# A change to a kernel

A Trainium2 kernel in Tile for eight cores. Each change is traced through the code before it is run; then its result is given, and at the end why.

## The inputs

From the reference program:

~~~python
D_MODEL = 1024
BATCH = 1
SEQ = 256
DEPTH = 1
PLE_DIM = 256
EPS = 1e-6
GDN_HEADS = 8
GDN_DK = 128
GDN_DV = 128
GDN_CONV = 4
GDN_CHUNK = 64
GDN_QK = GDN_HEADS * GDN_DK
GDN_V = GDN_HEADS * GDN_DV
FOX_HEADS = 16
FOX_HD = 64
FOX_W = FOX_HEADS * FOX_HD
FOX_QBLOCK = 128
N_EXPERTS = 64
TOP_K = 8
D_EXPERT = 256
D_SHARED = 256
ROUTED_SCALE = 2.5
MOE_TOKEN_BLOCK = 128
IN_SPLITS = (2 * GDN_QK + GDN_V, GDN_V, GDN_HEADS, GDN_HEADS, 3 * FOX_W, FOX_HEADS, 2 * D_MODEL)
D_IN = 2 * GDN_QK + 2 * GDN_V + 2 * GDN_HEADS + 3 * FOX_W + FOX_HEADS + 2 * D_MODEL
kernel_name = 'hybrid_gdn_fox_moe_block'
_drawn_inputs = setup_float32
def setup_float32(seed: int = 0) -> dict:
    key = jax.random.key(0)
    ks = jax.random.split(key, 32)
    f32 = jnp.float32
    L = DEPTH
    def nrm(k, shape, fan_in):
        return jax.random.normal(k, shape, f32) * (fan_in ** -0.5)
    def gain(k, shape):
        return 1.0 + 0.05 * jax.random.normal(k, shape, f32)
    dt = jnp.exp(jax.random.uniform(ks[5], (L, GDN_HEADS), f32, math.log(1e-3), math.log(0.1)))
    return {
        'x': jax.random.normal(ks[0], (BATCH, SEQ, D_MODEL), f32),
        'p': jax.random.normal(ks[1], (DEPTH, BATCH, SEQ, PLE_DIM), f32),
        'norm_mix': gain(ks[2], (L, D_MODEL)),
        'w_in': nrm(ks[3], (L, D_MODEL, D_IN), D_MODEL),
        'conv_w': nrm(ks[4], (L, GDN_CONV, 2 * GDN_QK + GDN_V), GDN_CONV),
        'a_log': jnp.log(jax.random.uniform(ks[6], (L, GDN_HEADS), f32, 1.0, 16.0)),
        'dt_bias': dt + jnp.log(-jnp.expm1(-dt)),
        'gdn_norm': gain(ks[7], (L, GDN_DV)),
        'fox_f_bias': 3.0 + 0.5 * jax.random.normal(ks[8], (L, FOX_HEADS), f32),
        'q_norm': gain(ks[9], (L, FOX_HD)),
        'k_norm': gain(ks[10], (L, FOX_HD)),
        'w_branch_gdn': nrm(ks[11], (L, GDN_V, D_MODEL), GDN_V),
        'w_branch_fox': nrm(ks[12], (L, FOX_W, D_MODEL), FOX_W),
        'w_out': nrm(ks[13], (L, D_MODEL, D_MODEL), D_MODEL),
        'norm_ffn': gain(ks[14], (L, D_MODEL)),
        'w_router': nrm(ks[15], (L, D_MODEL, N_EXPERTS), D_MODEL),
        'router_bias': 0.01 * jax.random.normal(ks[16], (L, N_EXPERTS), f32),
        'we_gate': nrm(ks[17], (L, N_EXPERTS, D_MODEL, D_EXPERT), D_MODEL),
        'we_up': nrm(ks[18], (L, N_EXPERTS, D_MODEL, D_EXPERT), D_MODEL),
        'we_down': nrm(ks[19], (L, N_EXPERTS, D_EXPERT, D_MODEL), D_EXPERT),
        'ws_gate': nrm(ks[20], (L, D_MODEL, D_SHARED), D_MODEL),
        'ws_up': nrm(ks[21], (L, D_MODEL, D_SHARED), D_MODEL),
        'ws_down': nrm(ks[22], (L, D_SHARED, D_MODEL), D_SHARED),
        'w_ple': nrm(ks[23], (L, PLE_DIM, D_MODEL), PLE_DIM),
        'ple_norm': gain(ks[24], (L, D_MODEL)),
        'ple_gate_norm': gain(ks[25], (L, D_MODEL)),
        'w_ple_gate': nrm(ks[26], (L, D_MODEL, D_MODEL), D_MODEL),
    }
def setup_float32(seed=0):
    import zlib
    import numpy as np
    out = dict(_drawn_inputs(seed))
    spreads = {}
    factors = {'ple_norm': 3.012, 'ple_gate_norm': 7.603}
    for name, (base, spread) in spreads.items():
        noise = np.random.default_rng([zlib.crc32(name.encode()), seed]).standard_normal(out[name].shape)
        drawn = base * np.exp(spread * noise) if base else spread * noise
        out[name] = jnp.asarray(drawn.astype(out[name].dtype))
    for name, factor in factors.items():
        out[name] = (out[name] * factor).astype(out[name].dtype)
    return out
def setup_inputs():
    return {k: jnp.asarray(v).astype(jnp.bfloat16) for k, v in setup_float32(0).items()}
~~~

## The kernel

This version passes the check below. Parts that the changes do not touch are left out, as marked.

~~~python
import contextlib
import math
import ml_dtypes
import numpy as np
from concourse import mybir, bass
ALU = mybir.AluOpType
AF = mybir.ActivationFunctionType
BF = mybir.dt.bfloat16
F32 = mybir.dt.float32
HF = mybir.dt.float16
C8 = ("core_a", "core_b", "hbm")
EPS = 1e-6
NEG = -60000.0
EL0, E1, E2 = 3, 2, 1
def input_shard_spec():
    col = (None, None, C8)
    return {
        "w_branch_gdn": col, "w_branch_fox": col, "w_out": col, "w_ple_gate": col, "w_ple": col,
        "we_gate": (None, C8, None, None), "we_up": (None, C8, None, None), "we_down": (None, C8, None, None),
        "ws_gate": (None, C8, None), "ws_up": (None, C8, None), "ws_down": (None, C8, None),
        "w_router": (None, C8, None),
        "a_log": (None, C8), "dt_bias": (None, C8), "fox_f_bias": (None, C8), "ple_norm": (None, C8),
    }
# ... lines 24 to 56 left out
def kernel(tc, ins, outs):
    nc = tc.nc
    V, P, S, T, Y = nc.vector, nc.gpsimd, nc.scalar, nc.tensor, nc.sync
    out = outs[0]
    G = [list(range(8))]
# ... lines 62 to 64 left out
    NC = cnp.shape[1]
    pid = Y.partition_id()
    pidv = V.partition_id()
    order = mybir.DependencyInfo(mybir.DependencyClass.NoSync, mybir.DependencyReason.DATA)
    hard = mybir.DependencyInfo(mybir.DependencyClass.Sync, mybir.DependencyReason.DATA)
    def after(a, b, kind=order):
        tc.add_manual_dep(getattr(a, "ins", a), getattr(b, "ins", b).name, kind, reason="order")
    phase = {"pre": None, "ops": []}
    def act(o, i, f, **kw):
        r = S.activation(o, i, f, **kw)
        if f in (AF.Exp, AF.Ln, AF.Tanh):
            if phase["pre"] is not None:
                after(r, phase["pre"])
            phase["ops"].append(r)
        return r
    def table(name):
        p_ = S.preload_act_table_set(name)
        for o in phase["ops"]:
            after(p_, o)
        phase["pre"], phase["ops"] = p_, []
    def mm(o, l, r, st=True, sp=True, skip=False):
        return T.matmul(o, lhsT=l, rhs=r, start=st, stop=sp, skip_group_check=True)
    with tc.sbuf_pool(name="cst", bufs=1) as cp, contextlib.ExitStack() as stk:
        wst = contextlib.ExitStack()
        wp = wst.enter_context(tc.sbuf_pool(name="wk", bufs=1))
        def ct(shape, dt, name):
            return cp.tile(shape, dt, name=name)
        def w_(shape, dt, name, tag=None, bufs=1):
            if tag is None:
                return wp.tile(shape, dt, name=name)
            return wp.tile(shape, dt, name=name, tag=tag, bufs=bufs)
        at = w_
        cst = ct([128, NC], HF, "cst")
        def K(name, a=0, b=None):
            o, n = coff[name]
            return cst[:, o + a:o + (n if b is None else b)]
        IDN = K("ident")
        nhalf = ct([128, 2], F32, "nhalf")
        V.memset(nhalf[:], -0.5)
        x = w_([128, 2, 1024], BF, "x")
        nA = coff["strict"][0]
        win = ins["w_in"][0]
        rowsl = bass.ds(pid * 128, 128)
        xab = w_([128, 32], BF, "xab")
        xrt = w_([128, 64], BF, "xrt")
        xs1 = w_([128, 8, 4], BF, "xs1")
        xsr = w_([128, 2, 256], BF, "xsr")
        xs2 = w_([128, 8, 128], BF, "xs2")
        rowsA = ct([8, 128], BF, "rowsA")
        rowsA2 = ct([12, 128], BF, "rowsA2")
        rowsB = ct([3, 128], BF, "rowsB")
        idb = ct([128, 128], BF, "idb")
        S.dma_start(out=idb[:], in_=idram[:])
        for t in range(2):
            (Y if t == 0 else S).dma_start(out=x[:, t, :], in_=ins["x"][0, t * 128:(t + 1) * 128, :])
        Y.dma_start(out=xab[:, 0:16], in_=win[rowsl, 4096:4112])
        Y.dma_start(out=xab[:, 16:32], in_=win[rowsl, 7184:7200])
        Y.dma_start(out=rowsA[0:8, :], in_=ins["norm_mix"][0].rearrange("(r c) -> r c", c=128))
        r0 = {"nm": ("A", 0), "cv0": ("A", 8), "gn": ("B", 0), "qn": ("B", 1), "kn": ("B", 2)}
        par = ct([128, 4], BF, "par")
        rbias = ct([128, 64], BF, "rbias")
        plen = ct([128, 128], BF, "plen")
        def wload(name, src, f=at):
            w = f([128, 8, 128], BF, name)
            Y.dma_start(out=w[:], in_=src.rearrange("(k p) c -> p k c", p=128))
            return w
        def win_load(name, off):
            return wload(name, win[:, bass.ds(pid * 128 + off, 128)])
# ... lines 133 to 151 left out
        for i, k_ in enumerate(("norm_ffn", "ple_gate_norm")):
            Y.dma_start(out=gownb[:, i:i + 1], in_=ins[k_][0, bass.ds(pid * 128, 128)].unsqueeze(1))
        wple = w_([128, 2, 128], BF, "wple")
        Y.dma_start(out=wple[:], in_=ins["w_ple"][0].rearrange("(k p) c -> p k c", p=128))
# ... lines 156 to 168 left out
        def eload(n, dep=None):
            for _ in range(n):
                if eloads:
                    d_, s_ = eloads.pop(0)
                    r_ = Y.dma_start(out=d_, in_=s_.rearrange("(k p) c -> p k c", p=128))
                    if dep is not None:
                        after(r_, dep, hard)
# ... lines 176 to 184 left out
        with tc.collective(replica_groups=G, shared_outs=[s[:] for s in shared], sems=10) as cc:
            def ag(i, dst, src, pat="R p f -> S p R f", **kw):
                cc.remote_dma_broadcast_einops(dst, src, remote_sem=cc.sems[i], **({"repeat": pat} if not kw else kw))
                return cc.wait_inc(cc.sems[i], 16, acquire=[dst])
            eload(EL0)
            xw = xr2
            def warm(n, dep, tag):
                p_ = ps(tag, (128, 512))
                for i in range(n):
                    after(mm(p_[:], IDN, cst[:, 0:512], i == 0, i == n - 1), dep, hard)
            with tc.psum_pool(name="psA", bufs=2) as pp:
# ... lines 196 to 199 left out
                def ps(tag, shape=(128, 512), dt=F32):
                    return pp.tile(list(shape), dt, tag=tag, name=tag, bufs=nb[tag])
                table("natural_log_exp_and_others")
                gcol = {"A": ct([128, 20], F32, "gcolA"), "B": ct([128, 3], F32, "gcolB")}
                def gc(name, k=0):
                    g_, o_ = r0[name]
                    return gcol[g_][:, o_ + k:o_ + k + 1]
                def rsq(dst, src, scale, name):
                    t_ = w_([128, 2], F32, name)
                    V.tensor_scalar(out=t_[:], in0=src, scalar1=scale, scalar2=EPS, op0=ALU.mult, op1=ALU.add)
                    P.tensor_tensor(out=dst, in0=t_[:], in1=nhalf[:], op=ALU.pow)
                ssq = w_([128, 2], F32, "ssq")
                rs1 = w_([128, 2], F32, "rs1")
# ... lines 213 to 226 left out
                HALF = (slice(0, 128), slice(128, 256))
                def dgcol(i):
                    return gc("cv0", 3 * (i % 4) + i // 4)
                def proj(w, tag="pj"):
                    p_ = ps(tag, (128, 256))
                    for k in range(8):
                        mm(p_[:], w[:, k, :], xnT[:, k, :], k == 0, k == 7)
                    return p_
                xps = {nm_: w_([128, 259], HF, f"xp{nm_}") for nm_ in "kqv"}
                def scaled(dst, p_):
                    V.tensor_tensor(out=dst, in0=p_, in1=rsB[:], op=ALU.mult)
                def dmy(n):
                    if "dm" not in st:
                        st["dm"] = ps("aux", (128, 512))
                    for i in range(n):
                        mm(st["dm"][:, 0:256], zero[:, 0:128], zero[:, 0:256], True, True)
                def convmm(nm_, ci, tag="pj"):
                    p_ = ps(tag, (128, 256))
                    for i in range(4):
                        mm(p_[:], dg[:, ci * 4 + i, :], xps[nm_][:, i:i + 256], i == 0, i == 3)
                    st["c", nm_] = p_
                    st["E", nm_] = w_([128, 256], F32, f"E{nm_}", "E", 3)
                    st["r", nm_] = w_([128, 256], HF, f"cv{nm_}")
                def s1(nm_, src):
                    act(st["E", nm_][:], src, AF.Exp, scale=-1.0)
                def s2(nm_):
                    V.tensor_scalar(out=st["E", nm_][:], in0=st["E", nm_][:], scalar1=1e18, scalar2=1.0, op0=ALU.min, op1=ALU.add)
                def s3(nm_):
                    act(st["E", nm_][:], st["E", nm_][:], AF.Ln)
                    act(st["E", nm_][:], st["E", nm_][:], AF.Exp, scale=-1.0)
                def s4(nm_):
                    V.tensor_tensor(out=st["r", nm_][:], in0=st["E", nm_][:], in1=st["c", nm_][:], op=ALU.mult)
                sq = {nm_: w_([128, 256], HF, f"sq{nm_}") for nm_ in "kq"}
                def sqr(nm_):
                    V.tensor_tensor(out=sq[nm_][:], in0=st["r", nm_][:], in1=st["r", nm_][:], op=ALU.mult)
                def tsum(dst, src):
                    for t in range(2):
                        mm(dst[:, t:t + 1], src[:, HALF[t]], K("ones", 0, 1))
                with tc.manual_schedule(engines={mybir.EngineType.PE, mybir.EngineType.DVE, mybir.EngineType.Activation, mybir.EngineType.Pool}):
                    def pdg(ci):
                        for i in range(4 * ci, 4 * ci + 4):
                            P.tensor_scalar(out=dg[:, i, :], in0=IDN, scalar1=dgcol(i), scalar2=None, op0=ALU.mult)
                    P.dma_start(out=par[:, 0:1], in_=ins["a_log"][0].partition_broadcast(128))
                    P.dma_start(out=par[:, 1:2], in_=ins["dt_bias"][0].partition_broadcast(128))
                    P.dma_start(out=par[:, 2:4], in_=ins["fox_f_bias"][0].partition_broadcast(128))
                    P.tensor_copy(xs1[:, :, 0:1], xab[:, 0:8].unsqueeze(2))
                    P.tensor_scalar(out=xs1[:, :, 1:2], in0=xab[:, 8:16].unsqueeze(2), scalar1=-1.0, scalar2=None, op0=ALU.mult)
                    P.tensor_scalar(out=xs1[:, :, 2:4], in0=xab[:, 16:32].rearrange("p (s h) -> p s h", h=2), scalar1=-1.0, scalar2=None, op0=ALU.mult)
                    cc.remote_dma_broadcast_einops(xr1[:], xs1[:], remote_sem=cc.sems[0], rearrange="R p S f -> S p R f")
# ... lines 276 to 281 left out
                    for nm_ in "kqv":
                        V.memset(xps[nm_][:, 0:3], 0.0)
                    act(cst[:, 0:128], idb[:], AF.Copy)
                    pts = [ps("gd", (128, 2, 256), BF) for k2 in range(3)]
                    pts.append(ps("aux", (128, 2, 256), BF))
# ... lines 287 to 295 left out
                    def xe(k, eng):
                        src, dst = pts[k // 2][:, k % 2, :], xnT[:, k, :]
                        if eng is V:
                            V.tensor_scalar(out=dst, in0=src, scalar1=gc("nm", k), scalar2=None, op0=ALU.mult)
                        else:
                            act(dst, src, AF.Copy, scale=gc("nm", k))
                    xe(0, V)
                    xe(2, S)
# ... lines 304 to 327 left out
                    for i, k in enumerate(ko):
                        mm(pkk[:, 0:256], wk[:, k, :], xnT[:, k, :], i == 0, i == 7)
                        if i == 3:
                            prs = ps("fx", (128, 256))
                            for t in range(2):
                                mm(prs[:, HALF[t]], rsh[:, t:t + 1].to_broadcast([128, 128]), IDN, True, False)
                                mm(prs[:, HALF[t]], rsl[:, t:t + 1].to_broadcast([128, 128]), IDN, False, True)
                    act(rsB[:], prs[:], AF.Copy)
                    for i in range(4, 8):
                        V.tensor_scalar(out=dg[:, i, :], in0=IDN, scalar1=dgcol(i), scalar2=None, op0=ALU.mult)
# ... lines 338 to 357 left out
                    for t in range(2):
                        V.scalar_tensor_tensor(out=u[:, t, :], in0=pab[:, t, :], scalar=rs1[:, t:t + 1], in1=bia[:], op0=ALU.mult, op1=ALU.add)
                    ua = w_([128, 2, 4], F32, "ua")
                    V.scalar_tensor_tensor(out=ua[:], in0=u[:], scalar=-1.0, in1=u[:], op0=ALU.mult, op1=ALU.max)
                    act(ua[:], ua[:], AF.Exp, scale=-1.0)
                    act(ua[:], ua[:], AF.Ln, bias=1.0)
# ... lines 364 to 374 left out
                    L = w_([128, 2, 4], F32, "L")
                    Lh = w_([128, 2, 4], HF, "Lh")
                    Ll = w_([128, 2, 4], HF, "Ll")
                    V.scalar_tensor_tensor(out=L[:], in0=u[:], scalar=0.0, in1=ua[:], op0=ALU.max, op1=ALU.add)
                    V.tensor_tensor(out=L[:], in0=L[:], in1=coe[:].unsqueeze(1).to_broadcast([128, 2, 4]), op=ALU.mult)
                    V.tensor_scalar(out=Lh[:], in0=L[:], scalar1=-200.0, scalar2=None, op0=ALU.max)
# ... lines 381 to 410 left out
                    W = w_([128, 5], F32, "W")
# ... lines 412 to 445 left out
                    def ev(t, dst, src):
                        return act(dst, src, AF.Copy) if t == 0 else V.tensor_copy(dst, src)
                    def hop(name, n, fn, pe=lambda: None, post=lambda: None):
                        r_ = []
                        pts = [ps("gd", (128, n, 128)) for _ in range(2)]
                        for t in range(2):
                            fn(t, pts[t])
                        pe()
                        for t in range(2):
                            d_ = w_([128, n, 128], HF, f"{name}{t}", f"hp{t}", 3)
                            ev(t, d_[:], pts[t][:])
                            r_.append(d_)
                        post()
                        return r_
# ... lines 460 to 477 left out
                    def part(key, w, a, b):
                        if a == 0:
                            st[key] = ps("pj", (128, 256))
                        for k in range(a, b):
                            mm(st[key][:], w[:, k, :], xnT[:, k, :], k == 0, k == 7)
                    def pe1():
                        part("fq", wfq, 0, 4)
# ... lines 485 to 497 left out
                    def pe2():
                        st["pcq"] = ps("tr", (128, 2))
                        tsum(st["pcq"], sq["q"])
                        part("fq", wfq, 4, 8)
                    def po2():
                        act(lnq[:], st["pcq"][:], AF.Ln, bias=128 * EPS, scale=128.0)
                        s3("v")
                        act(bet[:], L[:, :, 1], AF.Exp)
                    def pe3():
                        part("fk", wfk, 0, 4)
                    def po3():
                        scaled(fraw["q"][:], st["fq"][:])
                        V.scalar_tensor_tensor(out=rq[:], in0=lnq[:], scalar=-0.5, in1=csS[:, :, 0], op0=ALU.mult, op1=ALU.add)
                        V.tensor_copy(rqh[:], rq[:])
                        act(fsq2[:, 0, :], fraw["q"][:], AF.Square)
                    def pe4():
                        pt = ps("tr", (128, 3), BF)
                        T.transpose(pt[:], rowsB[:], idb[0:3, 0:3])
                        st["rb"] = pt
                        part("fk", wfk, 4, 8)
                    def po4():
                        s4("v")
                        V.tensor_tensor(out=rql[:], in0=rq[:], in1=rqh[:], op=ALU.subtract)
                        V.tensor_copy(gcol["B"][:], st["rb"][:])
                    def pe5():
                        p2 = ps("fx", (128, 2, 256))
                        st["bn"] = p2
                        mm(p2[:, 0, :], K("bones"), fsq2[:, 0, :])
                        pa = ps("aux", (128, 4, 128))
                        st["pa"] = pa
                        mm(pa[:, 0:2, :], IDN, K("causalT").unsqueeze(1).to_broadcast([128, 2, 128]), True, False)
                        for q_, (h_, l_) in enumerate(((rqh[:, 0:1], rql[:, 0:1]), (rqh[:, 1:2], rql[:, 1:2]), (Wh[:, 4:5], Wl[:, 4:5]), (rqh[:, 1:2], rql[:, 1:2]))):
                            mm(pa[:, q_, :], h_.to_broadcast([128, 128]), IDN, q_ > 1, False)
                            mm(pa[:, q_, :], l_.to_broadcast([128, 128]), IDN, False, q_ == 3)
                    def po5():
                        scaled(fraw["k"][:], st["fk"][:])
                        act(fsq2[:, 1, :], fraw["k"][:], AF.Square)
                    def pe6():
                        mm(st["bn"][:, 1, :], K("bones"), fsq2[:, 1, :])
                        part("z", wz, 0, 3)
                    def po6():
                        act(frr[:], st["bn"][:], AF.Ln, scale=1.0 / 64, bias=EPS)
                        V.tensor_scalar(out=qg8[:], in0=gc("qn"), scalar1=0.125, scalar2=None, op0=ALU.mult)
                    def pe7():
                        part("z", wz, 3, 8)
                    def po7():
                        act(frr[:], frr[:], AF.Exp, scale=-0.5)
                        V.scalar_tensor_tensor(out=fq["q"][:], in0=fraw["q"][:], scalar=qg8[:], in1=frr[:, 0, :], op0=ALU.mult, op1=ALU.mult)
                        act(eD[:, 2, :], st["pa"][:, 2, :], AF.Exp, bias=W[:, 3:4])
                        act(eD[:, 3, :], st["pa"][:, 3, :], AF.Exp, bias=W[:, 4:5])
                    def pe8():
                        pt = ps("tr", (128, 2, 128), HF)
                        vT = st["r", "v"]
                        for t in range(2):
                            T.transpose(pt[:, t, :], vT[:, HALF[t]], IDN)
                        st["vt"] = pt
                        score_pre(0)
                    def po8():
                        V.scalar_tensor_tensor(out=fq["k"][:], in0=fraw["k"][:], scalar=gc("kn"), in1=frr[:, 1, :], op0=ALU.mult, op1=ALU.mult)
                        scaled(zraw[:], st["z"][:])
                        for t in range(2):
                            act(eD[:, t, :], st["pa"][:, t, :], AF.Exp, bias=W[:, t:t + 1])
                        act(vb[:, 0, :], st["vt"][:, 0, :], AF.Copy, scale=bet[:, 0:1])
                    def pe9():
                        pq = ps("aux", (128, 4, 128))
                        st["pq"] = pq
                        mm(pq[:, 0, :], kT[:, HALF[1]], kT[:, HALF[0]])
                        mm(pq[:, 1, :], kT[:, HALF[0]], qT[:, HALF[1]])
                        for t in range(2):
                            mm(pq[:, 2 + t, :], kT[:, HALF[t]], qT[:, HALF[t]])
                        score(0)
                        score_pre(1)
                    def po9():
                        V.scalar_tensor_tensor(out=C1[:], in0=st["pq"][:, 0, :], scalar=-1.0, in1=eD[:, 2, :], op0=ALU.mult, op1=ALU.mult)
                        s1("z", zraw[:])
                        s2("z")
                        act(vb[:, 1, :], st["vt"][:, 1, :], AF.Copy, scale=bet[:, 1:2])
                    def score_pre(h):
                        psc = ps("pj", (128, 384))
                        st["psc", h] = psc
                        mm(psc[:], IDN, mf[:].rearrange("p a b -> p (a b)"), True, False)
                        for (a, t) in ((0, 0), (1, 0), (2, 1)):
                            for src in (nch, ncl):
                                mm(psc[:, a * 128:(a + 1) * 128], src[:, t, h:h + 1].to_broadcast([128, 128]), IDN, False, False, True)
                    def score(h):
                        hs = slice(64 * h, 64 * h + 64)
                        psc = st["psc", h]
                        mm(psc[:, 0:128], fq["q"][hs, 0:128], fq["k"][hs, 0:128], False, False, True)
                        mm(psc[:, 128:384], fq["q"][hs, 128:256], fq["k"][hs, 0:256], False, True, True)
                    def mxs(h):
                        psc = st["psc", h]
                        mx = w_([128, 2], F32, f"mx{h}")
                        V.tensor_reduce(out=mx[:, 0:1], in_=psc[:, 0:128], axis=mybir.AxisListType.X, op=ALU.max, negate=True)
                        V.tensor_reduce(out=mx[:, 1:2], in_=psc[:, 128:384], axis=mybir.AxisListType.X, op=ALU.max, negate=True)
                        st["mx", h] = mx
                    def soft_a(h):
                        psc, mx = st["psc", h], st["mx", h]
                        st["sm", h] = w_([128, 2], F32, f"sm{h}")
                        st["pe", h] = w_([128, 384], HF, f"pe{h}")
                        act(st["pe", h][:, 0:128], psc[:, 0:128], AF.Exp, bias=mx[:, 0:1], accum_out=st["sm", h][:, 0:1])
                    def soft_b(h):
                        psc, mx = st["psc", h], st["mx", h]
                        act(st["pe", h][:, 128:384], psc[:, 128:384], AF.Exp, bias=mx[:, 1:2], accum_out=st["sm", h][:, 1:2])
                    def norm(h):
                        rc = w_([128, 2], F32, f"rc{h}")
                        V.reciprocal(rc[:], st["sm", h][:])
                        pe = st["pe", h]
                        V.tensor_scalar(out=pe[:, 0:128], in0=pe[:, 0:128], scalar1=rc[:, 0:1], scalar2=None, op0=ALU.mult)
                        V.tensor_scalar(out=pe[:, 128:384], in0=pe[:, 128:384], scalar1=rc[:, 1:2], scalar2=None, op0=ALU.mult)
                    def ptr(h):
                        pt = ps("tr", (128, 384), HF)
                        for a in range(3):
                            T.transpose(pt[:, a * 128:(a + 1) * 128], st["pe", h][:, a * 128:(a + 1) * 128], IDN)
                        st["pt", h] = pt
                    def ptc(h):
                        pT = w_([128, 384], HF, f"pT{h}")
                        V.tensor_copy(pT[:], st["pt", h][:])
                        st["pT", h] = pT
                    def fout(h):
                        hs = slice(64 * h, 64 * h + 64)
                        if h == 0:
                            st["pof"] = ps("fx", (128, 256))
                        pof, pT = st["pof"], st["pT", h]
                        mm(pof[hs, 0:256], fv[:, 0, hs], pT[:, 0:256], True, False, True)
                        mm(pof[hs, 128:256], fv[:, 1, hs], pT[:, 256:384], False, True, True)
                    def pool_b():
                        P.dma_start(out=xsr[:, 0, :], in_=ins["ws_gate"][0])
                        P.dma_start(out=xsr[:, 1, :], in_=ins["ws_up"][0])
                        for g_ in range(2):
                            P.tensor_copy(xs2[:, :, 64 + 32 * g_:96 + 32 * g_], xsr[:, g_, :].rearrange("p (s f) -> p s f", s=8))
                        P.tensor_copy(xs2[:, :, 0:64], xrt[:].unsqueeze(1).to_broadcast([128, 8, 64]))
                        cc.remote_dma_broadcast_einops(xr2[:], xs2[:], remote_sem=cc.sems[1], rearrange="R p S f -> S p R f")
                        P.dma_start(out=rbias[:], in_=ins["router_bias"][0].partition_broadcast(128))
                        P.dma_start(out=plen[:], in_=ins["ple_norm"][0].partition_broadcast(128))
                        P.tensor_copy(iotx[:], K("iot").unsqueeze(2).to_broadcast([128, 64, 4]))
                    def b1(t, p_):
                        mm(p_[:, 0, :], nNt[:, t, :], nN[:, t, :])
                        mm(p_[:, 1, :], nN[:, t, :], nNt[:, t, :])
                    P1 = w_([128, 2, 128], HF, "P1")
                    for t in range(2):
                        P.tensor_tensor(out=P1[:, t, :], in0=nNt[:, t, :], in1=IDN, op=ALU.add)
                    N2 = hop("N2", 2, b1, pe1, po1)
                    def b2(t, p_):
                        mm(p_[:, 0, :], IDN, P1[:, t, :], True, False)
                        mm(p_[:, 1, :], IDN, IDN, False, False)
                        mm(p_[:, 0, :], N2[t][:, 0, :], P1[:, t, :], False, False)
                        mm(p_[:, 1, :], N2[t][:, 1, :], N2[t][:, 0, :], False, True)
                    XF = hop("XF", 2, b2, pe2, po2)
                    def b3(t, p_):
                        mm(p_[:, 0, :], XF[t][:, 0, :], XF[t][:, 1, :])
                        mm(p_[:, 1, :], XF[t][:, 1, :], XF[t][:, 0, :])
                    TT = hop("T8", 2, b3, pe3, po3)
                    fills = [(pe4, po4), (pe5, po5), (pe6, po6), (pe7, po7), (pe8, po8), (pe9, po9)]
                    for lv in range(2):
                        def c1(t, p_):
                            mm(p_[:, 0, :], TT[t][:, 1, :], nE[lv][:, t, :])
                            mm(p_[:, 1, :], nE[lv][:, t, :], TT[t][:, 1, :])
                        M_ = hop(f"M{lv}", 2, c1, *fills[3 * lv])
                        def c2(t, p_):
                            mm(p_[:, 0, :], IDN, TT[t][:, 0, :], True, False)
                            mm(p_[:, 1, :], IDN, IDN, False, False)
                            mm(p_[:, 0, :], M_[t][:, 1, :], TT[t][:, 0, :], False, False)
                            mm(p_[:, 1, :], M_[t][:, 0, :], M_[t][:, 1, :], False, True)
                        YF = hop(f"Y{lv}", 2, c2, *fills[3 * lv + 1])
                        last = lv == 1
                        def c3(t, p_):
                            if not last:
                                mm(p_[:, 0, :], YF[t][:, 1, :], YF[t][:, 0, :])
                            mm(p_[:, 0 if last else 1, :], YF[t][:, 0, :], YF[t][:, 1, :])
                        TT = hop(f"TT{lv}", 1 if last else 2, c3, *fills[3 * lv + 2])
# ... lines 668 to 678 left out
                    mm(pg_[:], C1[:], Tt[1])
                    act(u0[:], pu[:], AF.Copy)
                    mxs(0)
                    V.tensor_copy(Gt[:], pg_[:])
# ... lines 683 to 719 left out
                    for t in range(2):
                        act(fv[:, t, :], pv[:, t, :], AF.Copy, scale=rs1[:, t:t + 1])
                    table("exp_and_others")
                    norm(1)
# ... lines 724 to 769 left out
                    m2 = w_([128, 256], F32, "m2", "eQ")
                    V.scalar_tensor_tensor(out=m2[:], in0=tg[0], scalar=1.0, in1=pya[:, 0:256], op0=ALU.add, op1=ALU.mult)
                    pyf = ps("pj", (128, 256))
                    for k in range(8):
                        mm(pyf[:], wbf[:, k, :], ofA[:, k, :], k == 0, k == 7)
                    V.scalar_tensor_tensor(out=m1[:], in0=tg[1], scalar=1.0, in1=pyf[:], op0=ALU.add, op1=ALU.mult)
                    mt = ct([128, 256], HF, "mt")
                    mdep = V.tensor_tensor(out=mt[:], in0=m1[:], in1=m2[:], op=ALU.add)
                    ag(4, mA[:], mt[:])
                    eload(E2, mdep)
# ... lines 780 to 800 left out
                    for t in range(2):
                        act(hf[:, t * 128:(t + 1) * 128], phs[t][:], AF.Copy, scale=0.5)
                eload(24, gate_dep)
                ag(5, hA[:].bitcast(F32), pay[:].bitcast(F32))
            wst.close()
            wp = stk.enter_context(tc.sbuf_pool(name="wkB", bufs=1, reuse_waits="tile"))
            with tc.psum_pool(name="psB", bufs=1, reuse_waits="tile") as pp:
                def ps(tag, shape=(128, 512), dt=F32, bufs=4):
                    return pp.tile(list(shape), dt, tag=tag, name=tag, bufs=bufs)
                acc = [pp.tile([128, 2, 256], F32, name=f"acc{i}") for i in range(4)]
                for i in range(4):
                    mm(acc[i][:].rearrange("p a b -> p (a b)"), zero[:, 0:128], cst[:, 0:512], True, False)
                WR = xw
                warm(2, gate_dep, "mm")
                hss = w_([128, 2], F32, "hss")
                ess = w_([128, 2], F32, "ess")
                hstat = hA[:, :, 256:264].bitcast(F32)
                V.tensor_reduce(out=hss[:], in_=hstat[:, :, 0:2].rearrange("p r t -> p t r"), axis=mybir.AxisListType.X, op=ALU.add)
                rs2 = w_([128, 2], F32, "rs2")
                nrs2 = w_([128, 2], F32, "nrs2")
# ... lines 821 to 826 left out
                with tc.manual_schedule(engines={mybir.EngineType.PE, mybir.EngineType.DVE, mybir.EngineType.Activation}):
                    V.tensor_scalar(out=hs2t[:], in0=hss[:], scalar1=4.0 / 1024, scalar2=4.0 * EPS, op0=ALU.mult, op1=ALU.add)
                    P.tensor_tensor(out=hs2[:], in0=hs2t[:], in1=nhalf[:], op=ALU.pow)
                    V.tensor_scalar(out=rs2[:], in0=hs2[:], scalar1=2.0, scalar2=None, op0=ALU.mult)
                    V.tensor_scalar(out=nrs2[:], in0=hs2[:], scalar1=-2.0, scalar2=None, op0=ALU.mult)
                    def wacc(n):
                        for i in range(n):
                            mm(acc[i % 4][:].rearrange("p a b -> p (a b)"), zero[:, 0:128], zero[:], False, False)
                    prt = ps("mm", (128, 2, 64))
                    psh = ps("mm", (128, 2, 64))
# ... lines 837 to 847 left out
                    for t in range(2):
                        V.tensor_tensor(out=key[:, t, :], in0=key[:, t, :], in1=tb[:], op=ALU.add)
                    for t in range(2):
                        V.max(m8[:, t, :], key[:, t, :])
                    for t in range(2):
                        V.match_replace(rp[:, t, :], m8[:, t, :], key[:, t, :], -1e30)
# ... lines 854 to 858 left out
                    for t in range(2):
                        pt = ps("mm", (128, 1024), HF)
                        for k in range(8):
                            T.transpose(pt[:, k * 128:(k + 1) * 128], hA[:, k, t * 128:(t + 1) * 128], IDN)
                        act(hn[:, t, :], pt[:], AF.Copy, scale=rs2[:, t:t + 1])
                    wacc(6)
                    pp_ = ps("mm", (128, 2, 8))
                    mm(pp_[:, 0, :], K("tri"), mo[:, 0, :])
                    mm(pp_[:, 1, :], K("tri"), mo[:, 1, :], True, False)
                    mm(pp_[:, 1, :], K("ones"), mo[:, 0, :], False, True)
                    pcn = ps("mm", (1, 8))
                    for t in range(2):
                        mm(pcn[:], K("ones", 0, 1), mo[:, t, :], t == 0, t == 1)
                    posm = w_([128, 2, 8], HF, "posm")
                    V.tensor_tensor(out=posm[:], in0=pp_[:], in1=mo[:], op=ALU.mult)
                    Sm = w_([128, 2, 8, 64], HF, "Sm")
                    def slots():
                        for h_ in range(2):
                            for t in range(2):
                                V.tensor_tensor(out=Sm[:, t, 4 * h_:4 * h_ + 4, :].rearrange("p e s -> p s e"), in0=iotx[:, :, 0:4], in1=posm[:, t, 4 * h_:4 * h_ + 4].unsqueeze(1).to_broadcast([128, 64, 4]), op=ALU.is_equal)
                    slots()
                    cmax = w_([1, 1], F32, "cmax")
                    cmi = w_([1, 1], mybir.dt.int32, "cmi")
                    def sv(t, e0, n):
                        return Sm[:, t, e0:e0 + n, :].rearrange("p e s -> p (e s)")
                    sc = w_([128, 2, 64], F32, "sc")
                    for t in range(2):
                        act(sc[:, t, :], prt[:, t, :], AF.Exp, scale=nrs2[:, t:t + 1])
                    def gates():
                        V.tensor_reduce(out=cmax[:], in_=pcn[:], axis=mybir.AxisListType.X, op=ALU.max)
                        V.tensor_copy(cmi[:], cmax[:])
                        mk = w_([128, 2, 64], HF, "mk")
                        V.tensor_tensor(out=mk[:], in0=rp[:], in1=key[:], op=ALU.not_equal)
                        V.tensor_scalar(out=sc[:], in0=sc[:], scalar1=1.0, scalar2=None, op0=ALU.add)
                        V.reciprocal(sc[:], sc[:])
                        gsum = w_([128, 2], F32, "gsum")
                        gt = w_([128, 2, 64], F32, "gt")
                        for t in range(2):
                            V.scalar_tensor_tensor(out=gt[:, t, :], in0=sc[:, t, :], scalar=1.0, in1=mk[:, t, :], op0=ALU.mult, op1=ALU.mult, accum_out=gsum[:, t:t + 1])
                        V.reciprocal(gsum[:], gsum[:])
                        V.tensor_scalar(out=gsum[:], in0=gsum[:], scalar1=2.5, scalar2=None, op0=ALU.mult)
                        for t in range(2):
                            V.tensor_scalar(out=go[:, t, :], in0=gt[:, t, own], scalar1=gsum[:, t:t + 1], scalar2=None, op0=ALU.mult)
                    sg = w_([128, 2, 64], F32, "sg")
                    for t in range(2):
                        act(sg[:, t, :], psh[:, t, :], AF.Copy, scale=rs2[:, t:t + 1])
                    st_ = w_([128, 2, 32], F32, "st_")
                    act(st_[:], sg[:, :, 0:32], AF.Tanh, scale=0.5)
                    shd = w_([128, 2, 32], HF, "shd")
                    def shact():
                        V.scalar_tensor_tensor(out=st_[:], in0=st_[:], scalar=1.0, in1=sg[:, :, 0:32], op0=ALU.add, op1=ALU.mult)
                        V.scalar_tensor_tensor(out=shd[:], in0=st_[:], scalar=0.5, in1=sg[:, :, 32:64], op0=ALU.mult, op1=ALU.mult)
                    hG = w_([128, 8, 512], HF, "hG")
                    gsl = w_([128, 4], F32, "gsl")
                    GT = w_([128, 4, 256], HF, "GT")
                    shT = w_([32, 256], HF, "shT")
                    def gather(h_):
                        for k in range(0, 8, 2):
                            pg = ps("mm", (128, 2, 256))
                            for kk in range(2):
                                for t in range(2):
                                    mm(pg[:, kk, :], hn[:, t, (k + kk) * 128:(k + kk + 1) * 128], sv(t, 4 * h_, 4), t == 0, t == 1)
                            if k % 4 == 0:
                                act(hG[:, k:k + 2, 256 * h_:256 * h_ + 256], pg[:], AF.Copy)
                            else:
                                V.tensor_copy(hG[:, k:k + 2, 256 * h_:256 * h_ + 256], pg[:])
                    def extras():
                        pgs = ps("mm", (128, 4, 8))
                        for p_ in range(4):
                            for t in range(2):
                                mm(pgs[:, p_, :], sv(t, 2 * p_, 2), go[:, t, :], t == 0, t == 1)
                        gs8 = w_([128, 4, 8], F32, "gs8")
                        V.tensor_tensor(out=gs8[:], in0=pgs[:], in1=K("sel").rearrange("p (a b) -> p a b", b=8), op=ALU.mult)
                        V.tensor_reduce(out=gsl[:], in_=gs8[:], axis=mybir.AxisListType.X, op=ALU.add)
                        pt = ps("mm", (128, 4, 256), HF)
                        for p_ in range(4):
                            for t in range(2):
                                T.transpose(pt[:, p_, t * 128:(t + 1) * 128], sv(t, 2 * p_, 2), IDN)
                        V.tensor_copy(GT[:], pt[:])
                    def shared_t():
                        pt = ps("mm", (32, 256), HF)
                        for t in range(2):
                            T.transpose(pt[:, t * 128:(t + 1) * 128], shd[:, t, :], IDN)
                        V.tensor_copy(shT[:], pt[:])
                    def shared_x():
                        for d in range(8):
                            mm(acc[d // 2][:, d % 2, :], wsd[:, d * 128:(d + 1) * 128], shT[:], False, False, True)
                    hds = {}
                    def GUm(p_):
                        pg = ps("mm", (128, 512))
                        hds[p_] = pg
                        for k in range(8):
                            for j in range(2):
                                e = 2 * p_ + j
                                mm(pg[64 * j:64 * j + 64, :], hG[:, k, e * 64:(e + 1) * 64], wgu[e][:, k, :], k == 0, k == 7, True)
                    def GUe(p_):
                        pg = hds[p_]
                        tg_ = w_([128, 256], F32, f"etg{p_ % 2}")
                        act(tg_[:], pg[:, 0:256], AF.Tanh, scale=0.5)
                        V.scalar_tensor_tensor(out=tg_[:], in0=tg_[:], scalar=1.0, in1=pg[:, 0:256], op0=ALU.add, op1=ALU.mult)
                        hd = w_([128, 256], BF, f"ehd{p_ % 2}")
                        V.tensor_tensor(out=hd[:], in0=tg_[:], in1=pg[:, 256:512], op=ALU.mult)
                        hds[p_] = hd
                    def GU(p_):
                        GUm(p_)
                        GUe(p_)
                    def TR(p_):
                        hd = hds[p_]
                        pt = ps("mm", (128, 2, 128), BF)
                        for f in range(2):
                            T.transpose(pt[:, f, :], hd[:, f * 128:(f + 1) * 128], idb[:])
                        hT_ = w_([128, 2, 128], BF, f"ehT{p_ % 2}")
                        act(hT_[:], pt[:], AF.Copy)
                        hds[p_] = hT_
                    def DN(p_):
                        hT_ = hds[p_]
                        yo = w_([128, 1024], BF, f"eyo{p_ % 2}")
                        for hf_ in range(2):
                            pd = ps("mm", (128, 512))
                            for f in range(2):
                                for j in range(2):
                                    e = 2 * p_ + j
                                    mm(pd[64 * j:64 * j + 64, :], hT_[:, f, 64 * j:64 * j + 64], wd[e][:, f, hf_ * 512:(hf_ + 1) * 512], f == 0, f == 1, True)
                            if hf_ == 0:
                                act(yo[:, 0:512], pd[:], AF.Copy, scale=gsl[:, p_:p_ + 1])
                            else:
                                V.tensor_scalar(out=yo[:, 512:1024], in0=pd[:], scalar1=gsl[:, p_:p_ + 1], scalar2=None, op0=ALU.mult)
                        hds[p_] = yo
                    def SC(p_):
                        yo = hds[p_]
                        for d in range(8):
                            mm(acc[d // 2][:, d % 2, :], yo[:, d * 128:(d + 1) * 128], GT[:, p_, :], False, p_ == 3 and d % 2 == 1, True)
                    wacc(5)
                    gather(0)
                    GU(0)
                    gather(1)
                    GUm(1)
                    gates()
                    shact()
                    TR(0)
                    extras()
                    GUe(1)
                    shared_t()
                    shared_x()
                    V.tensor_reduce(out=ess[:], in_=hstat[:, :, 2:4].rearrange("p r t -> p t r"), axis=mybir.AxisListType.X, op=ALU.add)
                    rse = w_([128, 2], F32, "rse")
                    rsq(rse[:], ess[:], 1.0 / 1024, "rset")
                    eh = w_([128, 2, 128], F32, "eh")
                    for t in range(2):
                        V.tensor_scalar(out=eh[:, t, :], in0=eraw[:, t, :], scalar1=rse[:, t:t + 1], scalar2=None, op0=ALU.mult)
                    DN(0)
                    GU(2)
                    TR(1)
                    SC(0)
                    DN(1)
                    GU(3)
                    TR(2)
                    SC(1)
                    DN(2)
                    TR(3)
                    SC(2)
                    nmax = nc.values_load(cmi[0:1, 0:1], min_val=0, max_val=256)
                    DN(3)
                    with tc.If(nmax > 64):
                        gx = w_([128, 2, 8], F32, "gx")
# ... lines 1024 to 1033 left out
                        with tc.For_i(0, 8) as ei:
# ... lines 1035 to 1037 left out
                            for t in range(2):
                                pg = ps("mm", (128, 512))
                                for k in range(8):
                                    mm(pg[:], hA[:, k, t * 128:(t + 1) * 128], wgu[0][:, k, :], k == 0, k == 7)
                                act(xtg[:, t, :], pg[:, 0:256], AF.Tanh, scale=hs2[:, t:t + 1])
                                V.scalar_tensor_tensor(out=xtg[:, t, :], in0=xtg[:, t, :], scalar=1.0, in1=pg[:, 0:256], op0=ALU.add, op1=ALU.mult)
                                V.scalar_tensor_tensor(out=xhd[:, t, :], in0=xtg[:, t, :], scalar=gx[:, t, 0:1], in1=pg[:, 256:512], op0=ALU.mult, op1=ALU.mult)
                            pt = ps("mm", (128, 2, 2, 128), BF)
                            for t in range(2):
                                for f in range(2):
                                    T.transpose(pt[:, f, t, :], xhd[:, t, f * 128:(f + 1) * 128], idb[:])
                            V.tensor_copy(xhT[:], pt[:])
                            for d in range(8):
                                for f in range(2):
                                    mm(acc[d // 2][:, d % 2, :], wd[0][:, f, d * 128:(d + 1) * 128], xhT[:, f].rearrange("p t c -> p (t c)"), False, False)
                            V.tensor_copy(gy[:], gx[:])
                            V.tensor_copy(gx[:, :, 0:7], gy[:, :, 1:8])
                hfh = w_([128, 256], HF, "hfh")
                hfl = w_([128, 256], HF, "hfl")
                rs_ = w_([128, 8, 256], BF, "rs_")
                P.tensor_copy(hfh[:], hf[:])
                P.tensor_tensor(out=hfl[:], in0=hf[:], in1=hfh[:], op=ALU.subtract)
                with tc.manual_schedule(engines={mybir.EngineType.PE, mybir.EngineType.DVE, mybir.EngineType.Activation}):
                    SC(3)
                    act(rs_[:, 0:2, :], acc[0][:], AF.Copy)
                    V.tensor_copy(rs_[:, 2:4, :], acc[1][:])
                    act(rs_[:, 4:6, :], acc[2][:], AF.Copy)
                    V.tensor_copy(rs_[:, 6, :], acc[3][:, 0, :])
                    sdep = act(rs_[:, 7, :], acc[3][:, 1, :], AF.Copy)
                    ag(6, rA, rs_[:], rearrange="R p S f -> S p R f")
                    p2s = [ps("mm", (128, 128)) for _ in range(2)]
                    for t in range(2):
                        mm(p2s[t][:], IDN, hfh[:, t * 128:(t + 1) * 128], True, False)
                        mm(p2s[t][:], IDN, hfl[:, t * 128:(t + 1) * 128], False, False)
                    warm(7, sdep, "mm")
                h2f = w_([128, 256], F32, "h2f")
                pay2 = w_([128, 264], BF, "pay2")
                P.memset(pay2[:, 256:264], 0.0)
                h2sq = w_([128, 256], BF, "h2sq")
                pss = ps("mm", (128, 2))
                for t in range(2):
                    tl = slice(t * 128, (t + 1) * 128)
                    for k in range(8):
                        mm(p2s[t][:], IDN, rA[:, k, tl], False, k == 7)
                    act(h2sq[:, tl], p2s[t][:], AF.Square)
                    V.tensor_scalar(out=pay2[:, tl], in0=p2s[t][:], scalar1=gown[:, 1:2], scalar2=None, op0=ALU.mult)
                for t in range(2):
                    mm(pss[:, t:t + 1], h2sq[:, t * 128:(t + 1) * 128], K("ones", 0, 1))
                pdep = V.tensor_copy(pay2[:, 256:264].bitcast(F32)[:, 0:2], pss[:])
                ag(7, hA[:].bitcast(F32), pay2[:].bitcast(F32))
# ... lines 1088 to 1094 left out
                he = w_([128, 2, 128], F32, "he")
                V.tensor_tensor(out=he[:], in0=pth[:], in1=eh[:], op=ALU.add)
                warm(5, pdep, "mm")
                h2s = w_([128, 2], F32, "h2s")
                rs3t = w_([128, 2], F32, "rs3t")
                rs3 = w_([128, 2], F32, "rs3")
                V.tensor_reduce(out=h2s[:], in_=h2A[:, :, 256:264].bitcast(F32)[:, :, 0:2].rearrange("p r t -> p t r"), axis=mybir.AxisListType.X, op=ALU.add)
                V.tensor_scalar(out=rs3t[:], in0=h2s[:], scalar1=4.0 / 1024, scalar2=4.0 * EPS, op0=ALU.mult, op1=ALU.add)
                P.tensor_tensor(out=rs3[:], in0=rs3t[:], in1=nhalf[:], op=ALU.pow)
                ptgs = [ps("mm", (128, 128)) for _ in range(2)]
                ob = w_([128, 2, 128], BF, "ob")
                tt_ = w_([128, 2, 128], F32, "tt_")
                for t in range(2):
# ... lines 1108 to 1110 left out
                    V.tensor_tensor(out=tt_[:, t, :], in0=tt_[:, t, :], in1=eh[:, t, :], op=ALU.mult)
                    V.tensor_tensor(out=ob[:, t, :], in0=tt_[:, t, :], in1=he[:, t, :], op=ALU.add)
                    cc.remote_dma_broadcast_einops(oA[:, t], ob[:, t, :], remote_sem=cc.sems[8 + t], repeat="R p f -> S p R f")
                for t in range(2):
# ... lines 1115 to 1118 left out
~~~

## The check

Each version is built for the chip and then run in the instruction-level simulator with its race detector on. The run must end, and the outputs must be finite and agree with the reference within bounds. A version can fail by a data race, a semaphore race, a deadlock, NaN or inf, wrong values, a read of memory that it has not written, or a refusal by the build. The simulator fills memory that was never written with NaN and refuses most reads of bytes that still belong to an earlier tile. Tile gives a tile its slot at its first write; tiles of one tag take their slots in the order in which the code first writes them, while other ready work may be reordered; a deadlock over slots is found when the kernel is built.

## Change 1, to the kernel above

~~~diff
--- before.py
+++ after.py
@@ -885,12 +885,9 @@
                     for t in range(2):
                         act(sc[:, t, :], prt[:, t, :], AF.Exp, scale=nrs2[:, t:t + 1])
                     def gates():
-                        V.tensor_reduce(out=cmax[:], in_=pcn[:], axis=mybir.AxisListType.X, op=ALU.max)
-                        V.tensor_copy(cmi[:], cmax[:])
                         mk = w_([128, 2, 64], HF, "mk")
                         V.tensor_tensor(out=mk[:], in0=rp[:], in1=key[:], op=ALU.not_equal)
-                        V.tensor_scalar(out=sc[:], in0=sc[:], scalar1=1.0, scalar2=None, op0=ALU.add)
-                        V.reciprocal(sc[:], sc[:])
+                        P.tensor_scalar(out=sc[:], in0=sc[:], scalar1=1.0, scalar2=-1.0, op0=ALU.add, op1=ALU.pow)
                         gsum = w_([128, 2], F32, "gsum")
                         gt = w_([128, 2, 64], F32, "gt")
                         for t in range(2):
@@ -989,16 +986,17 @@
                         for d in range(8):
                             mm(acc[d // 2][:, d % 2, :], yo[:, d * 128:(d + 1) * 128], GT[:, p_, :], False, p_ == 3 and d % 2 == 1, True)
                     wacc(5)
+                    gates()
                     gather(0)
                     GU(0)
                     gather(1)
-                    GUm(1)
-                    gates()
                     shact()
                     TR(0)
                     extras()
-                    GUe(1)
                     shared_t()
+                    V.tensor_reduce(out=cmax[:], in_=pcn[:], axis=mybir.AxisListType.X, op=ALU.max)
+                    V.tensor_copy(cmi[:], cmax[:])
+                    GU(1)
                     shared_x()
                     V.tensor_reduce(out=ess[:], in_=hstat[:, :, 2:4].rearrange("p r t -> p t r"), axis=mybir.AxisListType.X, op=ALU.add)
                     rse = w_([128, 2], F32, "rse")
@@ -1059,11 +1057,10 @@
                 P.tensor_tensor(out=hfl[:], in0=hf[:], in1=hfh[:], op=ALU.subtract)
                 with tc.manual_schedule(engines={mybir.EngineType.PE, mybir.EngineType.DVE, mybir.EngineType.Activation}):
                     SC(3)
-                    act(rs_[:, 0:2, :], acc[0][:], AF.Copy)
-                    V.tensor_copy(rs_[:, 2:4, :], acc[1][:])
-                    act(rs_[:, 4:6, :], acc[2][:], AF.Copy)
-                    V.tensor_copy(rs_[:, 6, :], acc[3][:, 0, :])
-                    sdep = act(rs_[:, 7, :], acc[3][:, 1, :], AF.Copy)
+                    V.tensor_copy(rs_[:, 0:2, :], acc[0][:])
+                    act(rs_[:, 2:4, :], acc[1][:], AF.Copy)
+                    V.tensor_copy(rs_[:, 4:6, :], acc[2][:])
+                    sdep = act(rs_[:, 6:8, :], acc[3][:], AF.Copy)
                     ag(6, rA, rs_[:], rearrange="R p S f -> S p R f")
                     p2s = [ps("mm", (128, 128)) for _ in range(2)]
                     for t in range(2):
~~~

### Trace

**Step 1. The hunks.**
- Hunk 1, `gates()`: the reduce of `pcn` into `cmax` and the copy into `cmi` leave the function. A DVE add and reciprocal on `sc` become one Pool `tensor_scalar`, add 1.0 then pow -1.0, in place on [128, 2, 64] F32.
- Hunk 2, call order: `gates()` moves ahead of `gather(0)`. `GUm(1)` and `GUe(1)` become `GU(1)` after `shared_t()`. The `cmax`/`cmi` pair stands after `shared_t()`. This touches the PSUM tag "mm" (4 slots) and the tiles `etg1`, `ehd1`, `sc`, `mk`, `gt`, `gsum`, `go`.
- Hunk 3, evacuation: `acc[0]` and `acc[2]` go to DVE, `acc[1]` and `acc[3]` to ScalarE. `acc[3]` becomes one instruction, `rs_[:, 6:8, :]`, which is now `sdep`.

**Step 2. Is the Pool instruction legal?** `P.tensor_scalar(out=sc[:], in0=sc[:], scalar1=1.0, scalar2=-1.0, op0=ALU.add, op1=ALU.pow)`. `sc` comes from `w_`, so it is SBUF; the Trainium skill's PSUM page forbids Pool only a PSUM operand. Both scalars are immediates. Pool `tensor_scalar` already stands in `pdg`, and Pool `ALU.pow` stands in `rsq` as a `tensor_tensor`. The pairing of pow with an immediate in Pool's `tensor_scalar` is not printed elsewhere, and the Trainium skill does not say whether a builder check refuses it. This stays a small residue.

**Step 3. Value of the Pool result.** `act(sc[:, t, :], prt[:, t, :], AF.Exp, scale=nrs2[...])` gives exp(-logit), which is not negative. Adding one gives a base of at least 1, so the pow has a positive base and no NaN arises. In plain arithmetic an infinite exp would give 0, as with the reciprocal. The value is 1/(1+e), the same sigmoid. The op works in place element by element, and each core reads and writes its own partitions.

**Step 4. Ordering of `sc` across engines.** ScalarE writes `sc` for t = 0 and 1, Pool rewrites it, then DVE reads it in `gt`. Tile records accesses of `sc` and places semaphores for RAW and WAW. The manual schedule names PE, DVE and Activation; Pool is left to the scheduler, which keeps dependencies. Could DVE wait on Pool while Pool waits on DVE? The Pool op needs only the two exps. Pool's earlier printed work, `hs2`, needs `hs2t`, issued earlier on DVE. Its later printed work, the pow in `rsq(rse...)`, needs `ess` and comes later. No cycle is visible.

**Step 5. Are `gates()` inputs ready before `gather(0)`?** `mk` reads `rp` and `key`. `rp` comes from `match_replace` and `key` from the add of `tb`, both earlier on DVE. `sc` is traced just above the definition of `gates`. `go` and `own` are used under the same names as before; their definitions are left out, but their first printed use only moves up past code that does not define them. `mk`, `gsum` and `gt` are still created once. `shact` needs `sg` and `st_`, both traced before the call list. `extras()` reads `go` in `mm(pgs[:, p_, :], sv(t, 2 * p_, 2), go[:, t, :], ...)`, well after `gates()`.

**Step 6. Does `pcn` starve the "mm" tag?** `pcn` takes one of four slots, and its last reader is now the reduce after `shared_t()`. Tiles first written meanwhile:
- `gather(0)`: 4
- `GU(0)`: 1
- `gather(1)`: 4
- `TR(0)`: 1
- `extras()`: 2
- `shared_t()`: 1

That is 13, against 10 before. If slots rotated strictly, the fourth tile after `pcn` would need its slot in both versions. In the old code `GU(0)` would then have waited on a reduce queued behind `GUe(0)` on DVE, a deadlock, yet that code builds. The allocator takes from a free pool, so three slots serve the rest.

Run with three slots. The pre-gather holders `prt`, `psh` and `pp_` are released by the `sc` acts, the `sg` acts and `posm`. None of those waits for the gathers. In `gather(0)`, k = 0 goes to ScalarE, k = 2 to DVE, k = 4 to ScalarE, and k = 6 takes the first freed slot. `GU(0)`'s tile is read by tanh and two DVE ops. `gather(1)` repeats the pattern. `TR(0)`'s tile is read by ScalarE. `extras()` holds `pgs`, then `pt`; with `pcn` that is three of four. `shared_t()` takes one, read by the `shT` copy.

**Step 7. Are those readers free to run?** New DVE order: `gates`, copies of `gather(0)`, `GUe(0)`, copies of `gather(1)`, `shact`, `gs8`, `gsl`, `GT`, `shT`, `cmax`, `cmi`, `GUe(1)`. Each PSUM reader needs PE work traced before it, and nothing ahead of it on DVE needs later PE work. ScalarE is alike: gather copies, tanh of pair 0, gather copies, `TR(0)` copy, tanh of pair 1. PE, DVE and ScalarE thus follow one common order, and the late `cmax` reduce frees its slot before `GU(1)` writes. No cycle over slots forms.

**Step 8. `GU(1)` and its users.** `GU(1)` sets `hds[1]` to the PSUM tile and then to `hd`. `TR(1)` comes after `DN(0)` and `GU(2)`, so it finds `ehd1` written. `TR(0)` reads `hds[0]` from `GU(0)`. `hG` columns 128:256, needed by experts 2 and 3, lie in 0:256, filled by `gather(0)`. `GU(2)` uses `etg0` and `ehd0`; their readers, in `GUe(0)` and `TR(0)`, are earlier.

**Step 9. `cmi` before the branch.** `nmax = nc.values_load(cmi[0:1, 0:1], ...)` stands after `SC(2)`. The new writes stand before `GU(1)`, so the loaded value is defined, and `pcn` is still held when `cmax` reads it.

**Step 10. The evacuation.** Each `acc` tile is [128, 2, 256] F32, 2048 bytes, one bank. Sources and destinations match: 0:2, 2:4, 4:6 and 6:8 are all [128, 2, 256], so every one of the eight `rs_` rows is written. DVE and ScalarE now read different banks; the old split of `acc[3]` across engines is gone, which removes a same-bank pair. PSUM reads on both engines with a bf16 SBUF output are allowed. `SC(3)` writes each bank before its reader, tracked by Tile. `ag(6, rA, rs_[:], ...)` reads all of `rs_` and depends on all four writers. `sdep` is still a ScalarE instruction, used by `warm(7, sdep, "mm")` only as an ordering source.

**Step 11. Weighing.** No read loses its writer, no slot cycle appears, and the values are algebraically the same. The riskiest new access is the late `pcn` read, closed by the free-pool slots and by its place ahead of `GU(1)` on DVE. The remaining doubt is the Pool add/pow immediate form. The forecast is a pass.

Verdict before the run: it passes the check (chance of passing: 87 in 100).

### Result

The version was refused by the build.

~~~text
AssertionError: tensor_scalar on nc.gpsimd: op0=add and op1=pow must each be one of bypass, add, subtract, mult, max, min, is_equal, is_gt, is_ge, is_le, is_lt, the Pool engine's TENSOR_SCALAR op set (neuron-cc: NCC_IXCG966 "Instruction engine check failed (Pool)"; a bit-vector op pair is a Vector-engine-only form there, NCC_IBIR766). not_equal and the bit-vector ops run on nc.vector.tensor_scalar; divide, pow, mod and abs_max on neither engine's tensor_scalar
~~~

## Trying a fix

The builder refuses `P.tensor_scalar(out=sc[:], ..., op0=ALU.add, op1=ALU.pow)` in `gates()`: the message allows add on Pool's `tensor_scalar` but rejects pow on either engine's form. Hunk 1 wrote this line; step 2 left its legality open. The other printed Pool `tensor_scalar` calls, in `pdg` and for `xs1`, use only mult, so none shares the slip. The repair must compute 1/(1+e) with legal instructions. Add 1.0 alone stays a Pool `tensor_scalar`; the power becomes a Pool `tensor_tensor`, the form that `rsq` and `hs2` already use, with a tile of -1.0 as the exponent. Returning to the DVE reciprocal would also be legal, but would undo the move to Pool.

~~~diff
--- before.py
+++ after.py
@@ -888,5 +888,8 @@
                         mk = w_([128, 2, 64], HF, "mk")
                         V.tensor_tensor(out=mk[:], in0=rp[:], in1=key[:], op=ALU.not_equal)
-                        P.tensor_scalar(out=sc[:], in0=sc[:], scalar1=1.0, scalar2=-1.0, op0=ALU.add, op1=ALU.pow)
+                        mone = w_([128, 2], F32, "mone")
+                        P.memset(mone[:], -1.0)
+                        P.tensor_scalar(out=sc[:], in0=sc[:], scalar1=1.0, scalar2=None, op0=ALU.add)
+                        P.tensor_tensor(out=sc[:], in0=sc[:], in1=mone[:].unsqueeze(2).to_broadcast([128, 2, 64]), op=ALU.pow)
                         gsum = w_([128, 2], F32, "gsum")
                         gt = w_([128, 2, 64], F32, "gt")
~~~

Each Pool instruction now has an operation that the message or an existing call permits, and the base stays at least 1. New are one [128, 2] F32 tile, 8 bytes per partition before padding, and a broadcast exponent, whose shape [128, 2, 64] matches `sc`. Both operands are in SBUF, and Tile orders memset, add, pow and the DVE read. The remaining risk is a fault in the moved calls or the late `pcn` read that the refusal hid; it looks small. Chance of passing: 86 in 100.

The patched version passed the check.

The run confirms that the refusal is gone and that the moved calls and the late `pcn` read pass with it; no hunk was tested alone, and the patched version was not run on a chip. The patch cures the fault and keeps the add and the power of the sigmoid on Pool; the exponential stays on ScalarE. It gives up the single fused instruction. The add could also stand on DVE, as in `rsq`.

## Why change 1 failed

The rule that decides the case comes from the message: the op list belongs to the engine together with the instruction form, here Pool's `tensor_scalar`, and holds for `op0` and `op1` separately; the message names no operand, shape or value. Before the change these lines kept to it: `sc` took its add and its reciprocal as two DVE instructions, with no power.

On a chip. The build refuses this version, so no program exists and nothing reaches a chip.

The trace in hindsight. Step 2 went wrong. It saw that "The pairing of pow with an immediate in Pool's `tensor_scalar` is not printed elsewhere" and then left it as "a small residue". The lines it cited do not support the form: `pdg` shows Pool `tensor_scalar` with `mult`, and `rsq` shows `pow` only in `tensor_tensor`. The printed code hinted at the rule: both `rsq` and `hs2` first form the sum with a DVE `tensor_scalar`, then raise it with a Pool `tensor_tensor` whose exponent is the constant tile `nhalf`. An immediate, if it were accepted, would have needed no such tile. That was evidence against the form, though not proof. Step 11 repeated the doubt and still forecast a pass.

Step 6 counts ten new "mm" tiles before the reduce in the old order, and a recount agrees: four, one, four and one for `GUm(1)`. It names the wrong tile, though. `gather(0)` alone takes four tiles after `pcn`, so under strict rotation the one that would need `pcn`'s slot is the k = 6 tile of `gather(0)`, not the tile of `GU(0)`. That tile's copy also stands ahead of the old reduce on DVE, so the supposed deadlock would be the same. Its inference that slots come from a free pool is not needed for this failure. Step 7 says that the late `cmax` reduce frees its slot "before `GU(1)` writes"; the code does not show that. The reduce comes earlier in the text, but it runs on DVE, and `GUm(1)` on PE has to wait for it only if its tile is given the slot of `pcn`. No cycle follows either way, since the reduce needs nothing from `GU(1)`. The pass of the patched version shows no second fault behind the refusal.

To carry over. When a change fuses ops into one instruction or moves them to Pool, check each op against that engine and that instruction form; `pow` in a Pool `tensor_tensor` does not license `pow` in `tensor_scalar`. A constant tile kept only as an exponent is a sign that the immediate form may be refused.
